# A change to a kernel

A Trainium2 kernel in raw Bass. Each change is traced through the code before it is run; then its result is given, and at the end why.

## The inputs

From the reference program:

~~~python
D_MODEL = 1024
BATCH = 1
SEQ = 256
DEPTH = 1
N_HEADS = 16
HEAD_DIM = 64
ATTN_WIDTH = N_HEADS * HEAD_DIM
KV_LATENT = 128
IDX_HEADS = 8
IDX_DIM = 64
TOPK_MAX = 256
Q_BLOCK = 128
RNN_WIDTH = 1024
RNN_BLOCKS = 16
RNN_BLOCK_DIM = RNN_WIDTH // RNN_BLOCKS
CONV_WIDTH = 4
LRU_C = 8.0
NORM_EPS = 1e-6
SPLITS = (ATTN_WIDTH, KV_LATENT, IDX_HEADS * IDX_DIM, IDX_DIM, IDX_HEADS, ATTN_WIDTH, RNN_WIDTH, RNN_WIDTH, 2 * D_MODEL)
IN_WIDTH = sum(SPLITS)
ROPE_THETA = 500000.0
MLA_HEADS = 8
MLA_NOPE = 64
MLA_ROPE = 32
MLA_V = 64
KV_LORA = 4 * MLA_V
Q_LORA = 3 * KV_LORA
ATTN_Q_BLOCK = 128
MOBA_HEADS = 8
MOBA_HD = 64
MOBA_ROT = MOBA_HD // 4
MOBA_BLOCK = 256
MOBA_TOPK = 3
MOBA_Q_CHUNK = 32
N_GROUPS = 4
EXPERTS_PER_GROUP = 8
N_EXPERTS = N_GROUPS * EXPERTS_PER_GROUP
EXPERT_TOPK = 2
EXPERT_FF = 256
EXPERT_BLOCK = 256
IN_WIDTH_2 = sum(IN_SPLITS)
_drawn_inputs = setup_inputs
def setup_inputs(seed=0):
    out = dict(first_inputs(seed))
    for name, value in second_inputs(seed + 1).items():
        if name != "x":
            out[name + "_2"] = value
    return out
def setup_inputs(seed=0):
    import zlib
    import numpy as np
    out = dict(_drawn_inputs(seed))
    spreads = {}
    factors = {'b_merge': 8.0,
     'kv_norm_gain': 8.0,
     'idx_ln_bias': 3.736,
     'conv_b': 2.815,
     'b_rg_a': 30.679,
     'b_rg_x': 8.0,
     'attn_norm_2': 7.525,
     'q_norm_2': 8.0,
     'kv_norm_2': 6.637,
     'b_router_group_2': 64.0,
     'final_norm_2': 21.599,
     'ffn_norm_2': 8.0,
     'b_router_expert_2': 21.76}
    for name, (base, spread) in spreads.items():
        noise = np.random.default_rng([zlib.crc32(name.encode()), seed]).standard_normal(out[name].shape)
        drawn = base * np.exp(spread * noise) if base else spread * noise
        out[name] = jnp.asarray(drawn.astype(out[name].dtype))
    for name, factor in factors.items():
        out[name] = (out[name] * factor).astype(out[name].dtype)
    return out
~~~

## The kernel

This version passes the check below. Parts that the changes do not touch are left out, as marked.

~~~python
import numpy as np
import concourse.bass as bass
from concourse import mybir
from contextlib import ExitStack
F32 = mybir.dt.float32
F32R = mybir.dt.float32r
I32 = mybir.dt.int32
U32 = mybir.dt.uint32
ACT = mybir.ActivationFunctionType
ALU = mybir.AluOpType
AX = mybir.AxisListType
P = 128
# ... lines 13 to 25 left out
ROPE, MROT = 32, 16
# ... lines 27 to 85 left out
def build(nc, x_t, vecs, consts, w_rg, w_uk, w_uv, w_kr, w_router, w_dense, w_expert, final_row, out):
    ctx = ExitStack()
    with ctx:
        def sb(name, shape, dt=F32):
            return ctx.enter_context(nc.sbuf_tensor(name, shape, dt))
        def sem(name):
            return ctx.enter_context(nc.semaphore(name))
# ... lines 93 to 188 left out
        def xe_block(g, half, couple):
            n = xe_at[g][half, couple]
# ... lines 191 to 211 left out
        D0, D1, L0, L1, TB, QB, OB, UB = [ctx.enter_context(nc.psum_tensor(n, [P, 512], F32))
                                          for n in ("D0", "D1", "L0", "L1", "TB", "QB", "OB", "UB")]
        DB, LB = [D0, D1], [L0, L1]
        ACC = [[D0, D1], [TB, UB]]
        IB = [L0, L1, TB, OB]
        CB = [QB, UB, L0, L1]
        ss2, rinv1, rinv2, inv_raw = TB[:, 0:T], TB[:, T:2 * T], OB[:, 0:T], TB[:, 0:T]
# ... lines 219 to 256 left out
        picked, gathered, xe_ready, weighted, swt_mm, swt_ready = [sem(n) for n in (
            "slots_picked", "tokens_gathered", "tokens_staged", "slot_weights_ready", "slot_weights_transposed",
            "slot_weights_t_ready")]
        gu_done, gate_t, silu_e, act_ready, at_mm, at_ready, y_mm, ye_ready, comb = [sem(n) for n in (
# ... lines 261 to 277 left out
        def kept(eng, stage, i):
            freed(eng, FILL0[stage] + i)
        def filled(eng, stage, i):
            f = FILL0[stage] + i
# ... lines 282 to 288 left out
        def o_bank(m):
            return (UB, OB)[m % 2]
        rounding = {"engine": None, "advance": None}
        def x1_src(eng, stage):
            def src(c, w):
                kept(eng, stage, c // 2)
# ... lines 295 to 405 left out
        def _(pe):
# ... lines 407 to 417 left out
            def open_bank(stage, i):
                f = FILL0[stage] + i
# ... lines 420 to 422 left out
            def chunk(stage, c, src, kc=DC, split=None, per=2, between=None):
                bank = open_bank(stage, c // 2) if c % 2 == 0 else DB[(FILL0[stage] + c // 2) % 2]
                w = unit(UNIT0[stage] + c)
# ... lines 426 to 450 left out
            def chunk_pair(stage, src, split):
                bank = open_bank(stage, 0)
                for u, i in ((0, 0), (0, 1), (0, 2), (1, 0), (1, 1), (0, 3), (1, 2), (1, 3)):
                    w = unit(UNIT0[stage] + u)
# ... lines 455 to 514 left out
            for tt in range(NT):
                mm(QB[:, tt * IDXH:(tt + 1) * IDXH], zc[IDXD:P, 1, tt * P:(tt + 1) * P], ident[IDXD:P, IDXD:IDXD + IDXH],
                   start=(tt == 0), stop=(tt == NT - 1), skip_group_check=True)
            mm(OB[:, 0:T], C("center", P)[0:IDXD], zc[0:IDXD, 1, :], start=True, stop=True).then_inc(centered, 1)
# ... lines 519 to 527 left out
            def idx_scores(j0):
                for j in (j0, j0 + 2):
                    if j >= 4:
                        pe.wait_ge(idx_acc, j - 2)
                    for tt, (c0, n) in enumerate(((0, P), (P, T))):
                        for i in range(2):
                            lo = IDXD * i
                            last = mm(IB[(j + i) % 4][:, c0:c0 + n], qi[lo:lo + IDXD, j // 2, tt * P:(tt + 1) * P],
# ... lines 536 to 552 left out
            def values(n):
# ... lines 554 to 556 left out
                mm((OB, TB)[n % 2][:, :], cT[:, (n // 2) * P:(n // 2 + 1) * P],
# ... lines 558 to 567 left out
            def score_pair(a, q_of, k_of):
                pe.wait_ge(probs, a) if a else pe.wait_ge(gates, 8)
                for tt in range(NT):
                    c0, n = (0, P) if tt == 0 else (P, T)
                    for j in range(2):
                        last = mm(LB[j][:, c0:c0 + n], q_of(j, tt), k_of(j, n), start=True, stop=True)
# ... lines 574 to 609 left out
            def keys(m):
                if m:
                    pe.wait_ge(kk_ready, m)
                mm(QB[:, 0:T], wuk[:, m, :], cT, start=True, stop=True).then_inc(kk_mm, 1)
# ... lines 614 to 651 left out
            sum_folded(N_ATT2, QB, hT)
# ... lines 653 to 689 left out
            for k in range(DC):
                last = mm3(QB[0:2 * ROPE, 0:T], (wkr_hi, wkr), h2, np.s_[:, k, :], np.s_[:, k, :], k == 0, k == DC - 1)
# ... lines 692 to 718 left out
            def half_chunk(stage, i, src):
                bank, w = open_bank(stage, i), unit(UNIT0[stage] + i)
# ... lines 721 to 727 left out
                if todo:
                    chunk(*todo.pop(0), h2)
                else:
                    half_chunk("omoba", moba_todo.pop(0), (ob_hi, oB))
            for m in range(H2 + 1):
                a = H1 + 2 * m
                if m == H2:
                    pe.wait_ge(lo_of["ob"], 4)
                    gate_fill()
                if 0 < m < H2 // 2:
                    moba_scores(m)
                elif H2 // 2 <= m < H2:
                    h = 2 * m - H2
                    if h == 0:
                        kept(pe, "uq", 3)
                        kept(pe, "ukvk", 1)
                        kept(pe, "ukvv", 1)
                        pe.wait_ge(kr_ready, 3)
                    score_pair(a, lambda j, tt: qh[0:HD2 + ROPE, h + j, tt * P:(tt + 1) * P],
                               lambda j, n: kh[0:HD2 + ROPE, h + j, 0:n])
                if m:
                    transposes(a - 2)
                gate_fill()
                if m:
                    transposes(a - 1)
                if m < H2:
                    gate_fill()
                if m:
                    h, v = (2 * m - 2) % H2, (vb if 2 * m - 2 < H2 else vh)
                    pe.wait_ge(rooted, N_CKV2 + 1)
                    pv_pair(a - 2, lambda j, s: v[:, s, (h + j) * HD2:(h + j + 1) * HD2])
            while moba_todo:
                gate_fill()
            pe.wait_ge(lo_of["oa"], 4)
            for i in range(4):
                half_chunk("omla", i, (oa_hi, oA))
            pe.wait_ge(padz, 1)
            pe.wait_ge(s_in["wkr_wrt"], 32)
            def route(i):
                kept(pe, "out2", i)
                if i == 0:
                    pe.wait_ge(lo_of["oa"], 4)
                for c in (2 * i, 2 * i + 1):
                    for tt in range(NT):
                        mm(OB[:, tt * 64:tt * 64 + NG + NE], xT[:, c, tt * P:(tt + 1) * P], wrt[:, c, :],
                           start=(c + tt == 0), stop=(c == DC - 1), skip_group_check=True)
            def sum_tokens(*chunks):
                for c in chunks:
                    for tt in range(NT):
                        last = mm(OB[:, P + tt:P + tt + 1], x1_sq[:, c, tt * P:(tt + 1) * P], ones[:, 0:1],
                                  start=False, stop=(c == DC - 1), skip_group_check=True)
                return last
            chunk_pair("out2", (m2_hi, tg2), "m2")
            for c in range(2, 8):
                chunk("out2", c, (m2_hi, tg2))
                if c in (3, 5, 7):
                    route(c // 2 - 1)
            pe.wait_ge(folded, 3)
            sum_tokens(0)
            route(3)
            pe.wait_ge(sq, SQ0[N_FFN] + 4)
            sum_tokens(6, 7).then_inc(ssq, 1)
            pe.wait_ge(pt_ready, H1 + 2 * H2)
            for h in range(2):
                for tt in range(NT):
                    for c in range(4):
                        last = mm(ACC[tt][h][:, c * P:(c + 1) * P], xT[:, 4 * h + c, tt * P:(tt + 1) * P], ident,
                                  start=(c == 0), stop=False, skip_group_check=True)
                    last.then_inc(x2_in, 1)
            pe.wait_ge(onehot, 1)
            A = rt[:, 320:384]
            mm(QB[:, 0:2 * NE], C("before", P), A, start=True, stop=False, skip_group_check=True)
            mm(QB[:, NE:2 * NE], ones, A[:, 0:NE], start=False, stop=True, skip_group_check=True).then_inc(cnt_mm, 1)
            mm(L1[:, 0:2 * NE], ones, A, start=True, stop=True).then_inc(cnt_mm, 1)
            X, G, M, DN = L0, L1, OB, QB
# ... lines 803 to 810 stand in the diff
                        last = mm(into[:, c * P:(c + 1) * P], htok[:, tt, (c0 + c) * P:(c0 + c + 1) * P],
                                  sel[:, g % 2, tt, :], start=(tt == 0), stop=(tt == NT - 1))
                return last
            def sw_transposes(p):
                pe.wait_ge(weighted, p + 1)
                if p:
                    pe.wait_ge(at_ready, p)
                for tt in range(NT):
                    last = nc.tensor.transpose(M[:, tt * P:(tt + 1) * P], sw[:, p % 2, tt, :], ident)
                    if tt == 0:
                        last.then_inc(panel_used, 2)
                last.then_inc(swt_mm, 1)
# ... lines 823 to 830 stand in the diff
                    for m in range(2):
                        for e in range(2):
                            at_ = (2 * m + e) * WIN
                            last = mm(G[at_:at_ + WIN, 0:FF], x(4 * h + k, e), w[e][:, k, m, :],
                                      start=(h + k == 0), stop=(h * 4 + k == DC - 1))
                    if counted and (k == 1 or k == 3 and h == 0):
                        last.then_inc(panel_used, 2)
                return last
            def idle_products(n):
# ... lines 840 to 849 stand in the diff
                    return xe_block(p // 2, c // 4, p % 2)[:, c % 4, e * WIN:(e + 1) * WIN]
                if p + 2 >= PAIRS:
# ... lines 852 to 859 stand in the diff
                if p == 0:
                    sw_transposes(0)
            def act_transposes(p):
                b = p % 2
                for k in range(2):
                    last = nc.tensor.transpose(M[:, k * P:(k + 1) * P], th[:, b, FF + k * P:FF + (k + 1) * P], ident)
                return last
            def down(p, b, counted=True):
                w = [expert_panel(pe, 6 * p + 4 + h).rearrange("p (k e f) -> p k e f", e=2, k=2) for h in range(2)]
                if p + 1 == PAIRS:
                    pe.wait_ge(second_half[PANELS - 1], 16)
                for k in range(2):
                    for h in range(2):
                        for e in range(2):
                            at_ = (2 * h + e) * WIN
                            last = mm(DN[at_:at_ + WIN, :], actT[:, b, k, e * WIN:(e + 1) * WIN], w[h][:, k, e, :],
                                      start=(k == 0), stop=(k == 1))
                    if k == 0 and counted:
                        last.then_inc(panel_used, 2)
                return last
            def last_down(h):
                w = expert_panel(pe, PANELS - 2 + h).rearrange("p (k e f) -> p k e f", e=2, k=2)
                for k in range(2):
                    if h and k:
                        pe.wait_ge(second_half[PANELS - 1], 16)
                    for q in range(2):
                        for e in range(2):
                            at_ = (2 * q + e) * WIN
                            last = mm((DN, X)[h][at_:at_ + WIN, 0:256], actT[:, (PAIRS - 1) % 2, k, e * WIN:(e + 1) * WIN],
                                      w[:, k, e, q * 256:(q + 1) * 256], start=(k == 0), stop=(k == 1))
                last.then_inc(y_mm, 1)
            def last_combine(h):
                pe.wait_ge(ye_ready, PAIRS + h)
                for turn in range(2):
                    if turn:
                        pe.wait_ge(half_added, 2 * h + 2)
                    for tt in range(NT):
                        q = (tt + turn) % 2
                        rows = slice(2 * WIN * q, 2 * WIN * (q + 1))
                        mm(ACC[tt][h][:, q * 256:(q + 1) * 256], swT[(PAIRS - 1) % 2][rows, tt * P:(tt + 1) * P],
                           ye[rows, (PAIRS - 1) % 2, h * 256:(h + 1) * 256],
                           start=False, stop=True, skip_group_check=True).then_inc(x2_ready if turn else half_added, 1)
            def add_experts(b, tt, release=0):
                for h in range(2):
                    rows = slice(2 * WIN * h, 2 * WIN * (h + 1))
                    last = mm(ACC[tt][h][:, :], swT[b][rows, tt * P:(tt + 1) * P], ye[rows, b, :],
                              start=False, stop=False, skip_group_check=True)
                    if release and h == 0:
                        last.then_inc(panel_used, release)
                return last
            def combine(p):
                pe.wait_ge(ye_ready, p + 1)
                pe.wait_ge(swt_ready, p + 1)
# ... lines 913 to 919 stand in the diff
            with pe.If(uncrowded):
                for p in range(PAIRS):
                    gate_up(p)
                    if 0 < p < PAIRS - 1:
                        combine(p - 1)
                    if p // 2 + 1 < GROUPS:
                        gather(p // 2 + 1, p % 2)
                    if p + 1 == PAIRS:
                        idle_products(2)
                    pe.wait_ge(act_ready, p + 1)
                    pe.wait_ge(swt_ready, p + 1)
                    act_transposes(p).then_inc(at_mm, 1)
                    pe.wait_ge(at_ready, p + 1)
                    if p:
                        pe.wait_ge(ye_ready, p)
                    if p + 1 < PAIRS:
                        down(p, p % 2).then_inc(y_mm, 1)
                        sw_transposes(p + 1)
                last_down(0)
                last_down(1)
                last_combine(0)
                last_combine(1)
            with pe.Else():
                for p in range(PAIRS):
                    with pe.Fori(0, WINDOWS) as j:
                        w = j + (p * WINDOWS + 1)
                        pe.wait_ge(picked, w + 1)
                        for c in range(DC):
                            for tt in range(NT):
                                last = mm(X[:, c * 2 * WIN:(c + 1) * 2 * WIN], htok[:, tt, c * P:(c + 1) * P],
                                          sel[:, 0, tt, 0:2 * WIN], start=(tt == 0), stop=(tt == NT - 1))
                        last.then_inc(gathered, 1)
                        pe.wait_ge(weighted, w + 1)
# ... lines 953 to 959 stand in the diff
                        pe.wait_ge(swt_ready, w)
                        act_transposes(0).then_inc(at_mm, 1)
                        pe.wait_ge(at_ready, w)
                        down(p, 0, counted=False).then_inc(y_mm, 1)
                        pe.wait_ge(ye_ready, w)
                        add_experts(0, 0)
                        add_experts(0, 1).then_inc(comb, 1)
                    pe.wait_ge(comb, (p + 1) * WINDOWS)
                    nc.tensor.transpose(M[:, 0:P], ident, ident).then_inc(panel_used, 12)
                for n in range(2 * NT):
                    nc.tensor.transpose(M[:, 0:P], ident, ident).then_inc(x2_ready, 1)
        @block.scalar
        def _(act):
            A_ = nc.scalar.activation
            taken = [0]
            def advance(n):
                while taken[0] < min(n, DENSE_UNITS):
                    j = taken[0]
                    if j == 0:
                        act.wait_ge(s_in["first_unit"], 16)
                    elif j % 2 == 0 or j == 1:
                        act.wait_ge(arrived[(j // 2) % DRING], 16 * (j // 2 // DRING + 1))
                    if j >= HI_UNITS:
                        act.wait_ge(unit_done, j - HI_UNITS + 1)
                    if j == 0:
                        A_(r32(hi_unit(0)[:, 0:UNIT // 2]), dense_unit(0)[:, 0:UNIT // 2], ACT.Copy).then_inc(first_half_ready, 1)
                    w = np.s_[:, 0 if j else UNIT // 2:width(j)]
                    A_(r32(hi_unit(j)[w]), dense_unit(j)[w], ACT.Copy).then_inc(hi_ready, 1)
                    taken[0] += 1
            rounding["engine"], rounding["advance"] = act, advance
            def round_pieces(name, full, hi, wait, pieces=4, per=2):
                for i in range(pieces):
                    wait(i)
                    A_(r32(hi[:, per * i:per * i + per, :]), full[:, per * i:per * i + per, :],
                       ACT.Copy).then_inc(hi_of[name], 1)
            def squares(n, src, dst=scr):
                nch = NORMS[n][0]
                if n and dst is scr:
                    act.wait_ge(ssq, n)
                for c in range(0, nch, 2):
                    w = min(2, nch - c)
                    A_(dst[:, c:c + w, :], src(c, w), ACT.Square).then_inc(sq, 1)
            def rootmean(n):
                act.wait_ge(ssq, n + 1)
                if n:
                    act.wait_ge(rinvd, n)
                act.wait_ge(vstep, 1)
                A_(root[:], UB[:, 0:T], ACT.Sqrt, bias=sp[:, 9, 0:1], scale=1.0 / NORMS[n][1]).then_inc(rooted, 1)
            def x_in(c, w):
                act.wait_ge(s_in["x0" if c < 4 else "x1"], 16)
                return xT[:, c:c + w, :]
            act.dma_start(xT[:, 0:4, :], x_half(0)).then_inc(s_in["x0"], 16)
            act.wait_ge(vstep, 1)
            A_(stat[:, 1, 2, 1:2], sp[:, 9, 0:1], ACT.Copy)
            act.wait_ge(s_in["vec"], 16)
            for c in range(DC):
                if c == 4:
                    advance(1)
                if c % 4 == 0:
                    act.wait_ge(s_in["x0" if c < 4 else "x1"], 16)
                A_(r32(x0_hi[:, c, :]), xT[:, c, :], ACT.Copy, scale=V("norm_gain", c)).then_inc(hi_of["x0"], 1)
            advance(2)
            squares(N_X, x_in)
            act.wait_ge(vstep, 1)
            A_(stat[:, 0, 2, 0:1], sp[:, 9, 0:1], ACT.Sqrt)
            advance(HI_UNITS)
            rootmean(N_X)
            advance(HI_UNITS + 2)
            act.wait_ge(centered, 1)
            A_(widx, QB[:, 0:2 * IDXH].rearrange("p (a b) -> p a b", a=2), ACT.Copy,
               scale=float(IDXH ** -0.5)).then_inc(widx_ready, 1)
            A_(sq1[:, 1, :], OB[:, 0:T], ACT.Square).then_inc(sq, 1)
            for i in range(4):
                if i == 2:
                    advance(HI_UNITS + 3)
# ... lines 1035 to 1074 left out
            def v1_in(n):
                act.wait_ge(v1_mm, n + 1)
                A_(v1[n // 2][:, (n % 2) * 512:(n % 2 + 1) * 512], (OB, TB)[n % 2][:, :], ACT.Copy).then_inc(v1_ready, 1)
# ... lines 1078 to 1099 left out
            def decays(c0, c1):
                for c in range(c0, c1):
# ... lines 1102 to 1107 left out
            def exps(a):
                act.wait_ge(maxed, a + 1)
                for tt in range(NT):
                    c0, n = (0, P) if tt == 0 else (P, T)
                    last = A_(LB[a % 2][:, c0:c0 + n], LB[a % 2][:, c0:c0 + n], ACT.Exp,
# ... lines 1113 to 1119 left out
            def half_tanh(f, stage, i):
                bank = filled(act, stage, i)
# ... lines 1122 to 1132 left out
            def keys_in(m):
# ... lines 1134 to 1136 left out
                A_(kk[:, m % 2, :], QB[:, 0:T], ACT.Copy).then_inc(kk_ready, 1)
# ... lines 1138 to 1185 left out
            def keep(stage, i, dst, n=2):
                bank = filled(act, stage, i)
# ... lines 1188 to 1259 left out
            A_(rt[:, 850:852], OB[:, P:P + 2], ACT.Sqrt, bias=sp[:, 9, 0:1], scale=1.0 / D).then_inc(rooted, 1)
# ... lines 1261 to 1272 left out
            X, G, M, DN = L0, L1, OB, QB
            def sw_in(p):
# ... lines 1275 to 1277 left out
                A_(swT[p % 2], M[:, 0:T], ACT.Copy).then_inc(swt_ready, 1)
            def gate_tanh(b):
                return A_(th[0:2 * WIN, b, 0:FF], G[0:2 * WIN, 0:FF], ACT.Tanh, scale=0.5)
            def act_in(b):
                return A_(actT[:, b], M[:, 0:2 * P].rearrange("p (a b) -> p a b", a=2)[:, :, 0:2 * WIN], ACT.Copy)
            def down_in(b):
                return A_(ye[:, b, :], DN[:, :], ACT.Copy)
# ... lines 1285 to 1299 left out
            with act.If(uncrowded):
                for p in range(PAIRS):
                    act.wait_ge(gu_done, p + 1)
# ... lines 1303 to 1320 left out
                for h in range(2):
                    act.wait_ge(y_mm, PAIRS + h)
                    A_(ye[:, (PAIRS - 1) % 2, h * 256:(h + 1) * 256], (DN, X)[h][:, 0:256], ACT.Copy).then_inc(ye_ready, 1)
# ... lines 1324 to 1326 left out
            with act.Else():
                for p in range(PAIRS):
                    with act.Fori(0, WINDOWS) as j:
                        w = j + (p * WINDOWS + 1)
                        act.wait_ge(swt_mm, w)
                        A_(swT[0], M[:, 0:T], ACT.Copy).then_inc(swt_ready, 1)
                        act.wait_ge(gu_done, w)
# ... lines 1334 to 1342 left out
        def _(pool):
            g = nc.gpsimd
            for n in range(DENSE_UNITS):
                pool.wait_ge(hi_ready, n + 1)
                for half in range(2):
                    cols = np.s_[:, half * width(n) // 2:(half + 1) * width(n) // 2]
# ... lines 1349 to 1352 left out
        def _(dve):
# ... lines 1354 to 1401 left out
            def scaled(stage, i, dst, scale):
                bank = filled(dve, stage, i)
# ... lines 1404 to 1412 left out
            norm(N_KIDX, lambda c: OB[:, 0:T], lambda c: kiT, "idx_ln_gain")
# ... lines 1414 to 1419 left out
            for j in range(IDXH):
# ... lines 1421 to 1423 left out
                for tt, (c0, n) in enumerate(tiles):
                    acc = score[:, c0:c0 + n]
                    last = stt(acc, IB[j % 4][:, c0:c0 + n], widx[:, tt, j:j + 1],
                               acc if j else C("causal", n, c0), ALU.mult, ALU.add)
                last.then_inc(idx_acc, 1)
            dve.wait_ge(idx_acc, IDXH)
            for tt, (c0, n) in enumerate(tiles):
                s = score[:, c0:c0 + n]
# ... lines 1432 to 1459 left out
            def bias_max(a):
# ... lines 1461 to 1470 left out
                for tt, (c0, n) in enumerate(tiles):
                    last = v.reduce_max(stat[:, a % 2, 0, tt:tt + 1], sa[:, c0:c0 + n], axis=AX.X, negate=True)
                last.then_inc(maxed, 1)
            def normalise(a):
# ... lines 1475 to 1478 left out
                for tt, (c0, n) in enumerate(tiles):
                    last = v.tensor_scalar(E[:, a % 2, c0:c0 + n], LB[a % 2][:, c0:c0 + n],
                                           stat[:, a % 2, 2, tt:tt + 1], None, ALU.mult)
                last.then_inc(probs, 1)
            def silu2(f, stage, i, dst):
                bank = DB[(FILL0[stage] + i) % 2]
# ... lines 1485 to 1535 left out
            def proj_end(stage, i, gate, other=None):
                bank = filled(dve, stage, i)
# ... lines 1538 to 1540 left out
                if other is not None:
                    kept(dve, stage, i)
                    v.tensor_tensor(g, g, other[:, 2 * i:2 * i + 2, :], ALU.add).then_inc(mixed, 1)
            def out_end(stage, i):
                bank = filled(dve, stage, i)
# ... lines 1546 to 1573 left out
            for half, squared in enumerate((scr, hT)):
                for i in (2, 3):
                    fold(squared, i, SQ0[N_FIN1] + 2 * i + 1 + half)
# ... lines 1577 to 1582 left out
            step(v.tensor_tensor(ss2, QB[:, 0:T], rinv[:], ALU.mult))
# ... lines 1584 to 1630 left out
            step(v.tensor_tensor(rot[64:96, 0, 0:T], QB[0:32, 0:T], cst[0:32, CST["cos_mla"]:CST["cos_mla"] + T], ALU.mult))
            step(v.tensor_tensor(rot[64:96, 1, 0:T], QB[32:64, 0:T], cst[32:64, CST["sin_mla"]:CST["sin_mla"] + T], ALU.mult))
# ... lines 1633 to 1657 left out
                    normalise(a + 1)
                if m >= 2:
                    head_split(m - 2)
            tg_a, tg_b = tg2[:, 0:8, :], tg2[:, 8:16, :]
            kept(dve, "gates", 7)
            proj_end("omoba", 0, tg_b)
            head_split(7)
            proj_end("omoba", 1, tg_b)
            for i in range(2, 4):
                proj_end("omoba", i, tg_b)
            for i in range(4):
                proj_end("omla", i, tg_a, tg_b)
                rest_of("m2", tg_a, m2_hi, 1, 2, i)
            for i in range(4):
                out_end("out2", i)
                if i in (1, 2):
                    dve.wait_ge(sq, SQ0[N_FFN] + i + 1)
                    ins = v.tensor_tensor(x1_sq[:, 0:2, :], x1_sq[:, 0:2, :], x1_sq[:, 2 * i:2 * i + 2, :], ALU.add)
                    step(ins)
                    if i == 2:
                        v.tensor_tensor(x1_sq[:, 0, :], x1_sq[:, 0, :], x1_sq[:, 1, :], ALU.add).then_inc(folded, 1)
            lgs = rt[:, 768:848].rearrange("p (a b) -> p a b", a=2)
            step(v.memset(lgs[:, :, NE + NG:40], TAKEN))
            def pair(a, n):
                return rt[:, a:a + 2 * n].rearrange("p (a b) -> p a b", a=2)
            iota = C("iota", SLOTS)
            gtop, gidx, gsel = pair(16, 8), pair(32, 8), pair(48, 8)
            oh, pen, em = pair(64, NG), pair(72, NG), pair(80, NE)
            etop, eidx, esel = pair(144, 8), pair(160, 8), pair(176, 8)
            OH = rt[:, 192:320].rearrange("p (a e b) -> p a e b", a=2, e=2)
            negm, sums, ex, diff = rt[:, 384:386], rt[:, 386:388], rt[:, 388:390], rt[:, 390:392]
            wgt, tmp = pair(400, 2), rt[:, 408:410]
            cnt, rank, wv, part = rt[:, 416:448], pair(560, NE), pair(624, NE), pair(688, NE)
            gpad = lgs[:, :, NE:NE + 8]
            dve.wait_ge(rooted, N_FFN + 1)
            v.reciprocal(rt[:, 848:850], rt[:, 850:852]).then_inc(rinvd, 1)
            dve.wait_ge(rinvd, N_FFN + 1)
            for tt in range(NT):
                last = stt(lgs[:, tt, 0:NE + NG], OB[:, tt * 64:tt * 64 + NE + NG], rt[:, 848 + tt:849 + tt],
                           V("b_router", 0, NE + NG), ALU.mult, ALU.add)
            step(last)
            for tt in range(NT):
                last = v.max(out=gtop[:, tt, :], in_=gpad[:, tt, :])
            step(last)
            for tt in range(NT):
                last = v.max_index(gidx[:, tt, :].bitcast(U32), gtop[:, tt, :], gpad[:, tt, :])
            step(last)
            step(v.tensor_tensor(oh, iota[:, 0:NG].unsqueeze(1).to_broadcast([P, 2, NG]),
                                 gidx[:, :, 0:1].bitcast(U32).to_broadcast([P, 2, NG]), ALU.is_equal))
            e4 = em.rearrange("p t (a b) -> p t a b", a=NG)
            step(v.tensor_scalar(pen, oh, -0.5, -TAKEN, ALU.add, ALU.mult))
            step(v.tensor_tensor(e4, lgs[:, :, 0:NE].rearrange("p t (a b) -> p t a b", a=NG),
                                 pen.unsqueeze(3).to_broadcast([P, 2, NG, EPG]), ALU.min))
            for tt in range(NT):
                last = v.max(out=etop[:, tt, :], in_=em[:, tt, :])
            step(last)
            for tt in range(NT):
                last = v.max_index(eidx[:, tt, :].bitcast(U32), etop[:, tt, :], em[:, tt, :])
            step(last)
            step(v.tensor_tensor(OH, iota[:, 0:NE].unsqueeze(1).unsqueeze(1).to_broadcast([P, 2, 2, NE]),
                                 eidx[:, :, 0:2].bitcast(U32).unsqueeze(3).to_broadcast([P, 2, 2, NE]), ALU.is_equal))
            v.tensor_tensor(pair(320, NE), OH[:, :, 0, :], OH[:, :, 1, :], ALU.add).then_inc(onehot, 1)
            v.tensor_scalar(negm, gtop[:, :, 0], -1.0, None, ALU.mult).then_inc(gate_neg, 1)
            v.tensor_tensor(diff, etop[:, :, 1], etop[:, :, 0], ALU.subtract).then_inc(topd, 1)
            dve.wait_ge(onehot, 1)
            v.tensor_scalar(rank, pair(320, NE), -1.0, BIG, ALU.add, ALU.mult).then_inc(vstep, 1)
            count[0] += 1
            X, G = L0, L1
            def pick(into, experts, shift=None):
                n = experts.stop - experts.start
                return v.tensor_tensor(into.rearrange("p t (e s) -> p t e s", e=n),
                                       rank[:, :, experts].unsqueeze(3).to_broadcast([P, NT, n, WIN]),
                                       iota[:, 0:WIN].unsqueeze(1).unsqueeze(1).to_broadcast([P, NT, n, WIN])
                                       if shift is None else
                                       iota[:, bass.ds(shift, WIN)].unsqueeze(1).unsqueeze(1).to_broadcast([P, NT, n, WIN]),
# ... lines 1733 to 1739 stand in the diff
                    last = v.tensor_tensor(
                        sw[:, b, tt, :].rearrange("p (h e s) -> p h e s", h=2, e=2),
                        chosen[:, tt, :].rearrange("p (e s) -> p e s", e=2).unsqueeze(1).to_broadcast([P, 2, 2, WIN]),
                        wv[:, tt, 2 * p:2 * p + 2].unsqueeze(1).unsqueeze(3).to_broadcast([P, 2, 2, WIN]), ALU.mult)
                return last
            def weights(p):
                if p >= 2:
                    dve.wait_ge(swt_mm, p - 1)
                dve.wait_ge(picked, p // 2 + 1)
                weigh(p % 2, sel[:, (p // 2) % 2, :, 2 * WIN * (p % 2):2 * WIN * (p % 2 + 1)], p).then_inc(weighted, 1)
            dve.wait_ge(cnt_mm, 1)
            dve.wait_ge(vstep, count[0])
            step(v.tensor_tensor(rank, rank, QB[:, 0:2 * NE].rearrange("p (a b) -> p a b", a=2), ALU.add))
            picks(0)
            dve.wait_ge(cnt_mm, 2)
            step(v.reduce_sum(cnt, L1[:, 0:2 * NE].rearrange("p (a b) -> p b a", a=2), axis=AX.X))
            step(v.reduce_max(tmp[:, 0:1], cnt, axis=AX.X))
            step(v.tensor_scalar(tmp[:, 0:1], tmp[:, 0:1], float(WIN), None, ALU.is_le))
            v.tensor_copy(rt[:, 544:545].bitcast(I32), tmp[:, 0:1]).then_inc(flagged, 1)
            def staged(into, tokens, c0, n):
# ... lines 1760 to 1768 stand in the diff
                for couple in range(2):
# ... lines 1770 to 1776 stand in the diff
            step(v.tensor_scalar(tmp, ex, 1.0, None, ALU.add))
            step(v.tensor_tensor(tmp, tmp, sums, ALU.mult))
            step(v.reciprocal(wgt[:, :, 0], tmp))
            step(v.tensor_tensor(wgt[:, :, 1], wgt[:, :, 0], ex, ALU.mult))
            v.tensor_tensor(wv, OH[:, :, 0, :], wgt[:, :, 0:1].to_broadcast([P, NT, NE]), ALU.mult)
            step(v.tensor_tensor(part, OH[:, :, 1, :], wgt[:, :, 1:2].to_broadcast([P, NT, NE]), ALU.mult))
            step(v.tensor_tensor(wv, wv, part, ALU.add))
            def expert_act(b, done, tanhs, n):
                t_ = th[0:2 * WIN, b, 0:FF]
                dve.wait_ge(tanhs, n)
                stt(t_, t_, 1.0, G[0:2 * WIN, 0:FF], ALU.add, ALU.mult).then_inc(done, 1)
                dve.wait_ge(done, n)
                return stt(th[0:2 * WIN, b, FF:2 * FF], t_, 0.5, G[2 * WIN:4 * WIN, 0:FF])
            def layer_out():
                dve.wait_ge(s_in["last_gain"], 16)
                for tt in range(NT):
                    dve.wait_ge(x2_sq, tt + 1)
                    last = v.tensor_tensor(y_out[:, tt, 0:512], ACC[tt][0][:, :], last_gain[:, 0:512], ALU.mult)
                dve.wait_ge(x2_sq, 2 * NT)
                v.tensor_tensor(stat[:, :, 1, 0], stat[:, :, 0, 0], stat[:, :, 0, 1], ALU.add).then_inc(x2_ms, 1)
                dve.wait_ge(x2_root, 1)
                v.reciprocal(stat[:, :, 1, 1], stat[:, :, 2, 0]).then_inc(x2_inv, 1)
                dve.wait_ge(x2_inv, 1)
                for tt in range(NT):
                    stt(y_out[:, tt, 512:1024], ACC[tt][1][:, :], stat[:, tt, 1, 1:2],
                        last_gain[:, 512:1024]).then_inc(out_scaled, 1)
# ... lines 1803 to 1809 stand in the diff
                picks(1)
                for p in range(PAIRS):
                    if p >= 2:
                        dve.wait_ge(at_mm, p - 1)
                    expert_act(p % 2, silu_e, gate_t, p + 1).then_inc(act_ready, 1)
                    if p + 2 < PAIRS:
                        weights(p + 2)
                    if p % 2 and (p + 3) // 2 < GROUPS:
                        picks((p + 3) // 2)
                    if p // 2 + 1 < GROUPS:
# ... lines 1820 to 1826 stand in the diff
                    with dve.Fori(0, WINDOWS) as j:
                        w = j + (p * WINDOWS + 1)
# ... lines 1829 to 1835 stand in the diff
                layer_out()
def chunks_of(w):
    k, m = w.shape
    return w.reshape(k // P, P, m // P, P).transpose(2, 1, 0, 3).reshape(m // P, P, k)
def k_major(w):
    k, m = w.shape
    return w.reshape(k // P, P, m).transpose(1, 0, 2)
def by_chunk(v):
    return v.reshape(-1, P).T
def units_of(a):
    return a.reshape(P, -1, UNIT).transpose(1, 0, 2)
def constants():
    f = np.float32
    t = np.arange(T, dtype=f)
    i = np.arange(P)
    c = {}
    c["ident"] = np.eye(P)
    c["center"] = np.where(i[:, None] < 64, (i[:, None] == i[None, :] % 64) - 1.0 / 64.0, 0.0)
    r = i % 64
    partner = np.where(r < 8, i + 8, np.where(r < 16, i - 8, -1))
    c["swap"] = (i[:, None] == partner[None, :])
    c["before"] = i[:, None] < i[None, :]
    tok = np.concatenate([np.tile(i[:, None], (1, P)), np.tile(i[:, None] + P, (1, T))], 1)
    key = np.concatenate([np.arange(P), np.arange(T)])[None, :]
    c["causal"] = np.where(key <= tok, 0.0, -BIG)
    c["dist"] = np.where(key <= tok, -(tok - key), -BIG)
    def tables(rot):
        half = rot // 2
        inv = np.power(f(500000.0), -np.arange(half, dtype=f) / f(half)).astype(f)
        ang = (t[:, None] * inv[None, :]).astype(f)
        return np.cos(ang).T, np.sin(ang).T
    cos, sin = tables(ROPE)
    rows = i % 16
    c["cos_mla"] = cos[rows]
    c["sin_mla"] = sin[rows] * np.where(i % 32 < 16, -1.0, 1.0)[:, None]
    cos, sin = tables(MROT)
    c["cos_moba"] = np.where((r < 16)[:, None], cos[r % 8], 1.0)
    c["sin_moba"] = sin[r % 8] * np.where(r < 8, -1.0, np.where(r < 16, 1.0, 0.0))[:, None]
    c["iota"] = np.tile(np.arange(SLOTS), (P, 1))
    return np.ascontiguousarray(np.concatenate([c[n] for n in CST], 1).astype(f))
def pack(g):
    w = g["w_in"][0]
    cut = np.cumsum([0, 1024, 128, 512, 64, 8, 1024, 1024, 1024, 2048])
    q, ckv, qi, ki, wi, ga, xr, gr, mg = [w[:, a:b] for a, b in zip(cut[:-1], cut[1:])]
    w2 = g["w_in_2"][0]
    cut = np.cumsum([0, QL, KL, ROPE, 512, 512, 512, D, D])
    cq, ck, kr, qb, kb, vb, gA, gB = [w2[:, a:b] for a, b in zip(cut[:-1], cut[1:])]
    half = ROPE // 2
    uq = g["w_uq_2"][0].reshape(QL, H2, HD2 + ROPE)
    uq = np.concatenate([uq, uq[:, :, HD2 + half:], uq[:, :, HD2:HD2 + half]], 2)
    uqu = np.pad(chunks_of(uq.reshape(QL, H2 * P)), ((0, 0), (0, 0), (0, UNIT - QL)))
    ukv = g["w_ukv_2"][0].reshape(KL, H2, 2 * HD2)
    uk = chunks_of(ukv[:, :, :HD2].reshape(KL, 512)).transpose(1, 0, 2).reshape(P, UNIT)
    uv = k_major(ukv[:, :, HD2:].reshape(KL, 512)).reshape(P, UNIT)
    parts = [chunks_of(a) for a in (np.concatenate([ckv, ki, np.pad(wi, ((0, 0), (0, 64 - IDXH)))], 1), qi, xr, q, ga, gr, mg,
                                    g["w_rnn_proj"][0], g["w_attn_proj"][0], g["w_out"][0], cq, ck, qb, kb)]
    parts.append(units_of(k_major(vb).reshape(P, 4 * UNIT)))
    parts += [uqu, uv[None], uk[None], chunks_of(np.concatenate([gA, gB], 1))]
    for name in ("w_o_moba_2", "w_o_mla_2"):
        parts.append(units_of(chunks_of(g[name][0]).transpose(1, 0, 2).reshape(P, 4 * UNIT)))
    parts.append(chunks_of(g["w_out_2"][0]))
    dense = np.concatenate(parts, 0)
    dense = dense.reshape(-1, 2, P, UNIT).transpose(0, 2, 1, 3).reshape(-1, P, 2 * UNIT)
    gate, up, down = (g[n][0] for n in ("w_exp_gate_2", "w_exp_up_2", "w_exp_down_2"))
    gu = np.stack([gate, up], 1).reshape(NE, 2, 2, 4, P, FF).transpose(0, 2, 4, 3, 1, 5).reshape(NE, 2, P, 2 * UNIT)
    dn = down.reshape(PAIRS, 2, 2, P, 2, 512).transpose(0, 4, 3, 2, 1, 5).reshape(PAIRS, 2, P, 2 * UNIT)
    order = []
    for e in range(0, NE, 2):
        order += [gu[e, 0], gu[e + 1, 0], gu[e, 1], gu[e + 1, 1], dn[e // 2, 0], dn[e // 2, 1]]
    expert = np.stack(order)
    idx2 = lambda a: np.concatenate([a, a])
    cols = {"conv_w": g["conv_w"][0].reshape(CONV * 8, P).T, "idx_ln_gain": idx2(g["idx_ln_gain"][0])[:, None],
            "idx_ln_bias": idx2(g["idx_ln_bias"][0])[:, None], "final_norm_gain": by_chunk(g["final_norm_gain"]),
            "ones": np.ones((P, P), np.float32),
            "b_router": np.tile(np.concatenate([g["b_router_expert_2"][0].reshape(-1), g["b_router_group_2"][0]]), (P, 1))}
# ... lines 1911 to 1918 left out
    wkr = k_major(np.concatenate([kr, kr[:, half:], kr[:, :half]], 1)).reshape(P, -1)
# ... lines 1920 to 1939 left out
~~~

## The check

Each version is built for the chip and then run in the instruction-level simulator with its race detector on. The run must end, and the outputs must be finite and agree with the reference within bounds. A version can fail by a data race, a semaphore race, a deadlock, NaN or inf, wrong values, a read of memory that it has not written, or a refusal by the build. The simulator fills memory that was never written with NaN and refuses most reads of bytes that still belong to an earlier tile.

## Change 1, to the kernel above

~~~diff
--- before.py
+++ after.py
@@ -803,8 +803,12 @@
             def gather(g, half):
                 pe.wait_ge(picked, g + 1)
                 if g:
-                    pe.wait_ge(xe_ready, 2 * g + half + 1)
+                    pe.wait_ge(xe_ready, 2 * g + half + 2)
                 gather_chunks(X, g, 4 * half, 4).then_inc(gathered, 1)
+            def gather_first():
+                pe.wait_ge(picked, 1)
+                gather_chunks(X[:, 0:2 * P], 0, 0, 2).then_inc(gathered, 1)
+                gather_chunks(X[:, 2 * P:4 * P], 0, 2, 2).then_inc(gathered, 1)
             def gather_chunks(into, g, c0, n):
                 for c in range(n):
                     for tt in range(NT):
@@ -823,8 +827,8 @@
             def gate_up_half(p, h, x, counted=True):
                 w = [expert_panel(pe, 6 * p + 2 * h + e).rearrange("p (k m f) -> p k m f", m=2, k=4) for e in range(2)]
                 for k in range(4):
-                    if k == 2 and h and p == 0 and counted:
-                        pe.wait_ge(xe_ready, 3)
+                    if k == 2 and p == 0 and counted:
+                        pe.wait_ge(xe_ready, 4 if h else 2)
                     if k == 2 and h and p + 1 == PAIRS:
                         for e in range(2):
                             pe.wait_ge(second_half[6 * p + 2 + e], 16)
@@ -840,10 +844,7 @@
                 for _ in range(n):
                     mm(X[:, :], ident, htok[:, 0, 0:512], start=True, stop=True)
             def gate_up(p):
-                if p == 0:
-                    pe.wait_ge(picked, 1)
-                    gather_chunks(DN, 0, 4, 2).then_inc(gathered, 1)
-                pe.wait_ge(xe_ready, 2 * (p // 2) + (3 if p else 1))
+                pe.wait_ge(xe_ready, 2 * (p // 2) + (4 if p else 1))
                 if p:
                     pe.wait_ge(act_ready, p)
                 def x(c, e):
@@ -852,8 +853,10 @@
                     idle_products(4)
                 gate_up_half(p, 0, x)
                 if p == 0:
+                    pe.wait_ge(picked, 1)
+                    gather_chunks(DN, 0, 4, 2).then_inc(gathered, 1)
                     gather_chunks(M, 0, 6, 2).then_inc(gathered, 1)
-                    pe.wait_ge(xe_ready, 2)
+                    pe.wait_ge(xe_ready, 3)
                 if p + 1 == PAIRS:
                     combine(p - 1)
                 gate_up_half(p, 1, x).then_inc(gu_done, 1)
@@ -913,7 +916,7 @@
                 add_experts(p % 2, 0, release=2 if p + 2 < PAIRS else 0)
                 add_experts(p % 2, 1).then_inc(comb, 1)
             pe.wait_ge(htok_ready, 2)
-            gather(0, 0)
+            gather_first()
             pe.wait_ge(htok_ready, 4)
             pe.wait_ge(flagged, 1)
             uncrowded = pe.value_load(rt[0:1, 544:545].bitcast(I32), min_val=0, max_val=1)
@@ -953,7 +956,7 @@
                         for tt in range(NT):
                             last = nc.tensor.transpose(M[:, tt * P:(tt + 1) * P], sw[:, 0, tt, :], ident)
                         last.then_inc(swt_mm, 1)
-                        pe.wait_ge(xe_ready, w + 1)
+                        pe.wait_ge(xe_ready, w + 2)
                         gate_up_half(p, 0, lambda c, e: xe[:, c, e * WIN:(e + 1) * WIN], counted=False)
                         gate_up_half(p, 1, lambda c, e: xe[:, c, e * WIN:(e + 1) * WIN], counted=False).then_inc(gu_done, 1)
                         pe.wait_ge(act_ready, w)
@@ -1733,7 +1736,7 @@
                                        ALU.is_equal)
             def picks(g):
                 if g >= 2:
-                    dve.wait_ge(gathered, 2 * g - 1)
+                    dve.wait_ge(gathered, 2 * g)
                 pick(sel[:, g % 2], slice(4 * g, 4 * g + 4)).then_inc(picked, 1)
             def weigh(b, chosen, p):
                 for tt in range(NT):
@@ -1760,9 +1763,8 @@
                 return v.tensor_tensor(into, tokens, V("ffn_norm_2", c0, n).unsqueeze(2).to_broadcast([P, n, 2 * WIN]),
                                        ALU.mult)
             def stage(g, half):
-                dve.wait_ge(gathered, 2 * g + half + (2 if g else 1))
-                if g:
-                    dve.wait_ge(gu_done, 2 * g - 2 + half)
+                dve.wait_ge(gathered, 2 * g + half + 3)
+                dve.wait_ge(gu_done, 2 * g - 2 + half)
                 stage_chunks(X, g, half, 0, 4).then_inc(xe_ready, 1)
             def stage_chunks(bank, g, half, c0, n):
                 tokens = bank[:, 0:n * P].rearrange("p (a b) -> p a b", a=n)
@@ -1770,7 +1772,9 @@
                     last = staged(xe_block(g, half, couple)[:, c0:c0 + n, :],
                                   tokens[:, :, 2 * WIN * couple:2 * WIN * (couple + 1)], 4 * half + c0, n)
                 return last
-            stage(0, 0)
+            for c0 in (0, 2):
+                dve.wait_ge(gathered, 1 + c0 // 2)
+                stage_chunks(X[:, c0 * P:(c0 + 2) * P], 0, 0, c0, 2).then_inc(xe_ready, 1)
             dve.wait_ge(flagged, 1)
             dve.wait_ge(expg, 2)
             dve.wait_ge(expt, 1)
@@ -1803,7 +1807,7 @@
             uncrowded = dve.value_load(rt[0:1, 544:545].bitcast(I32), min_val=0, max_val=1)
             with dve.If(uncrowded):
                 for c0, bank in ((0, QB), (2, OB)):
-                    dve.wait_ge(gathered, 2 + c0 // 2)
+                    dve.wait_ge(gathered, 3 + c0 // 2)
                     stage_chunks(bank, 0, 1, c0, 2).then_inc(xe_ready, 1)
                 weights(0)
                 weights(1)
@@ -1820,7 +1824,7 @@
                         stage(p // 2 + 1, p % 2)
                 layer_out()
             with dve.Else():
-                dve.wait_ge(xe_ready, 1)
+                dve.wait_ge(xe_ready, 2)
                 weights(0)
                 dve.wait_ge(weighted, 1)
                 for p in range(PAIRS):
@@ -1829,7 +1833,7 @@
                         pick(sel[:, 0, :, 0:2 * WIN], slice(2 * p, 2 * p + 2), j * WIN).then_inc(picked, 1)
                         dve.wait_ge(picked, w + 1)
                         weigh(0, sel[:, 0, :, 0:2 * WIN], p).then_inc(weighted, 1)
-                        dve.wait_ge(gathered, w + 1)
+                        dve.wait_ge(gathered, w + 2)
                         staged(xe, X[:, :].rearrange("p (a b) -> p a b", a=DC), 0, DC).then_inc(xe_ready, 1)
                         expert_act(0, silu_e, gate_t, w).then_inc(act_ready, 1)
                         dve.wait_ge(comb, w)
~~~

### Trace

1. Hunks in order.
 - `gather(g, half)`: the `xe_ready` wait rises by one. New `gather_first` fills bank L0 (`X`) in two parts, each incrementing `gathered`.
 - `gate_up_half`: at k == 2, p == 0, waits `xe_ready` 2 (h = 0) or 4 (h = 1).
 - `gate_up`: the QB (`DN`) gather moves behind the first half; waits become 1, 4 + 2(p//2), and 3.
 - The call `gather(0, 0)` becomes `gather_first()`.
 - Else branch on PE: `xe_ready` w+2.
 - `picks`: `gathered` 2g.
 - `stage`: `gathered` 2g+half+3, with `gu_done` unconditional.
 - `stage(0, 0)` becomes two `stage_chunks` over halves of L0.
 - If branch on DVE: `gathered` 3 + c0//2. Else branch: `xe_ready` 2 and `gathered` w+2.

2. `gathered` totals. `gather_first` gives 1 and 2, QB gives 3, OB (`M`) gives 4. Then `gather(1,0)` gives 5, `gather(1,1)` 6, `gather(2,0)` 7, so `gather(g,half)` lands at 2g+half+3. `stage(1,0)` waits 5 and `stage(1,1)` waits 6. The QB staging waits 3 and the OB staging 4. All name their own producer.

3. `picks(g)` overwrites `sel[:, g % 2]`, last read by the gathers of group g-2. For g = 2 these end at 4, and the wait is 2g = 4. For g = 3 they end with `gather(1,1)` at 6, and the wait is 6. These counts agree.

4. `xe_ready` totals. The halves of L0 give 1 and 2, QB 3, OB 4, `stage(1,0)` 5, `stage(1,1)` 6, in general 2g+half+3. `gather(1,0)` waits 4, past both L0 readers. `gather(1,1)` waits 5, so `stage(1,0)` has left L0. `gate_up(1)` waits 4, `gate_up(2)` 6, and `gate_up(14)` with g = 7, if PAIRS is 16, waits 18, which is `stage(7,1)`. The protection of L0 between later gathers holds.

5. First trip of `gate_up(0)`. `x(c, e)` for h = 0, k = 0 and 1 reads chunks 0 and 1, staged at count 1. For k = 2 and 3 it reads chunks 2 and 3, and the new wait for 2 covers them. For h = 1, wait 3 covers chunks 4 and 5, and wait 4 before k = 2 covers chunks 6 and 7. No chunk is read before it is written.

6. Could moving the QB gather close a cycle? DVE reaches `dve.wait_ge(gathered, 3 + c0 // 2)` after its two L0 stagings, the `flagged` wait and the weight work. PE needs `xe_ready` 2 for its first half, and DVE supplies it before any wait on count 3. PE then gathers into QB and OB without waiting for DVE beyond `picked` 1. No cycle appears. QB's previous reader, the `rank` addition, is wrapped in `step` before `picks(0)`, so `picked` 1 covers it. OB's logits were also read before `picks(0)`.

7. Removing the `if g` in `stage`: the printed calls are `stage(p // 2 + 1, p % 2)`, so g ≥ 1. For g = 1, half 0 the wait is `gu_done` 0, and for half 1 it is 1, as before. Nothing changes there.

8. Else branch. Two initial increments exist on both semaphores. For w = 1, PE's gather brings `gathered` to 3 and DVE waits w+2 = 3. The staging brings `xe_ready` to 3 and PE waits 3. Later trips add one each. QB and OB gathers do not run in this branch. `counted=False` skips the new k == 2 wait. The arithmetic holds for the last w as well.

9. Operands: `X[:, 0:2 * P]` and `X[:, 2 * P:4 * P]` are 256 fp32 columns each, and `gather_chunks` writes `into[:, c * P:(c + 1) * P]` for c = 0, 1. Both slices stay within one 2 KiB bank. `stage_chunks` slices `bank[:, 0:n * P]` with n = 2, legal for a VectorE read of PSUM. The destination columns `c0:c0 + n` are 0:2 and 2:4.

10. Now the new halves of L0 in time. PE issues
 `gather_chunks(X[:, 0:2 * P], 0, 0, 2).then_inc(gathered, 1)`
 and straight after
 `gather_chunks(X[:, 2 * P:4 * P], 0, 2, 2).then_inc(gathered, 1)`.
 The second consists of four matmuls (2 chunks × 2 token tiles), all 128 output partitions, columns 256 to 511 of L0. DVE does `dve.wait_ge(gathered, 1 + c0 // 2)`; at c0 = 0 it waits for 1, then reads columns 0 to 255 of the same bank on the same 128 partitions. Is there an ordering between that read and the second gather?

11. PE's second gather has no wait on `xe_ready`, and none stands between the two calls inside `gather_first`. DVE's first read has no wait on count 2; that comes only for c0 = 2. The bytes are disjoint, so no value is overwritten. The bank and all four quadrants are shared. The Trainium skill's PSUM page states that a TensorE write and a VectorE read in one bank and quadrant at once raise `PSUM_COLLISION`, disjoint columns included, and that guarding must be by bank and quadrant, not by address.

12. Does the schedule keep them apart by chance? The increment for 1 fires when the fourth matmul completes, and the next four are already queued behind it. DVE, having finished `picks(0)` and the `cnt` and flag steps, may reach its wait early or late. PE starts on `picked` 1, so both engines run from about the same moment: DVE has four small operations (`reduce_sum`, `reduce_max`, compare, copy) while PE does eight matmuls. The overlap is therefore likely but not guaranteed in time; what is certain is that no semaphore orders the pair.

13. Contrast with the other early gathers: chunks 4 and 5 go to QB and chunks 6 and 7 to OB, so DVE's staging of QB meets PE writing OB, a different bank. The old `stage(0, 0)` read L0 only after all eight matmuls. The L0 split is the only new case of a shared bank.

14. Weighing: the counts, the reuse of `sel`, the liveness and the Else branch all close. The unordered PE write and DVE read in bank L0 remain, early in the expert part and before either branch. Values would be right by address alone, so the forecast is a race on a PSUM bank, with a pass only if the detector compares bytes rather than banks.

Verdict before the run: it fails with a data race (chance of passing: 14 in 100).

### Result

The version failed with a data race.

~~~text
PsumBankConflict: PSUM bank conflict (core 0): DVE READ(L0) and the earlier PE WRITE(L0) both use PSUM bank 2, partitions 0-31, and nothing orders them: the earlier instruction is PE instruction #3612 and engine DVE is only synchronized with PE instructions through #3608.
Prior Instruction I-4600 :  PE Matmult out=[dt.float32@L0_set+384:[[512, 128], [1, 128]]] in=[dt.float32@wkr_set+128:[[512, 128], [1, 128]], dt.float32@big_set+9600:[[18944, 128], [1, 128]]] start_tensor_calc=False stop_tensor_calc=True tile_size=(128, 128) tile_position=(0, 0)  update:S[tokens_gathered]++1
Current Instruction I-10216 : DVE TensorTensor wait:S[tokens_gathered]>=1 out=[dt.float32@small_set+2048:[[5120, 128], [1, 128]]] in=[dt.float32@L0_set:[[512, 128], [128, 2], [1, 64]], dt.float32@vec_set+115:[[287, 128], [1, 2], [0, 64]]] op=AluOpType.mult 
~~~

## Trying a fix

Steps 10 to 12 found this fault: PE #3612, completing the second L0 gather, is unordered with DVE's staging read after `tokens_gathered` 1, which covers PE only through #3608. Each half needs its own bank; QB is free after `picked` 1, and `xe_ready` 2 protects its reuse.

~~~diff
--- before.py
+++ after.py
@@ -809,5 +809,5 @@
                 pe.wait_ge(picked, 1)
                 gather_chunks(X[:, 0:2 * P], 0, 0, 2).then_inc(gathered, 1)
-                gather_chunks(X[:, 2 * P:4 * P], 0, 2, 2).then_inc(gathered, 1)
+                gather_chunks(DN, 0, 2, 2).then_inc(gathered, 1)
             def gather_chunks(into, g, c0, n):
                 for c in range(n):
@@ -1773,7 +1773,7 @@
                                   tokens[:, :, 2 * WIN * couple:2 * WIN * (couple + 1)], 4 * half + c0, n)
                 return last
-            for c0 in (0, 2):
+            for c0, bank in ((0, X), (2, QB)):
                 dve.wait_ge(gathered, 1 + c0 // 2)
-                stage_chunks(X[:, c0 * P:(c0 + 2) * P], 0, 0, c0, 2).then_inc(xe_ready, 1)
+                stage_chunks(bank, 0, 0, c0, 2).then_inc(xe_ready, 1)
             dve.wait_ge(flagged, 1)
             dve.wait_ge(expg, 2)
~~~

DVE reads chunks 0 and 1 from L0 while PE writes chunks 2 and 3 to QB. The new risk is QB's reuse: the `rank` read ends before `picked` 1, and PE waits for `xe_ready` 2 before gathering chunks 4 and 5 there. The Else branch reaches `down` only after w + 2. All counts stay unchanged, so only a fault that the conflict hid, perhaps in left-out lines, weighs against a pass. Chance of passing: 88 in 100.

The patched version passed the check.

The simulator reported no unordered pair in the patched version, which was not run on a chip. The try's "Each half needs its own bank" is stricter than the rule: with both halves in L0, a PE wait for `xe_ready` 1 before the second gather would also order the pair. The patch cures the fault: chunks 2 and 3 now go to QB, another bank. It adds no wait and gives up no part of the change, since the gather of chunks 4 and 5 into QB already follows the `xe_ready` wait for 2 inside `gate_up_half`.

## Why change 1 failed

The rule is the one on the Trainium skill's PSUM page: guard by bank × quadrant. Before the change, `stage(0, 0)` waited for the one increment behind all eight L0 matmuls. The same page says that a colliding TensorE write and VectorE read mostly give the reader wrong data, so a chip is harmed when the two overlap.

The trace in hindsight. The forecast was right, and steps 10 and 11 decided it; both hold. The message settles the doubt left in step 14, "a pass only if the detector compares bytes rather than banks": it names a bank and partitions. Step 12's timing estimate, "The overlap is therefore likely", rests on a guess, since PE also waits on `htok_ready`, whose increments are left out; the finding does not need it. Step 3's "last read by the gathers of group g-2" is inexact: for g = 2, `weights(0)` and `weights(1)` read that part of `sel` after the wait for `gathered` 4. They run on DVE ahead of `picks(2)`, and in between `expert_act` makes DVE wait for its own later `silu_e` increment, which covers them, so the count that step 3 checks still holds. The trace named no second fault, and the run of the patched version showed none.

To carry over. When one PSUM gather is split so that its reader can start sooner, check whether the later part writes the same bank and quadrants while the first part is read; disjoint columns do not separate a TensorE write from a VectorE read.
